# A change to a kernel

A Trainium2 kernel in raw Bass. Each change is traced through the code before it is run; then its result is given, and at the end why.

## The inputs

From the reference program:

~~~python
D_MODEL = 1024
BATCH = 1
SEQ = 1024
DEPTH = 2
DEC_BATCH = 1
DEC_SEQ = 32
PAST_LEN = 512
CHUNK = 64
N_A = DEPTH // 2
N_B = DEPTH - N_A
GLA_HEADS = 4
GLA_DK = D_MODEL // 2 // GLA_HEADS
GLA_DV = D_MODEL // GLA_HEADS
GLA_GATE_RANK = 16
GLA_TAU = 16.0
MLA_HEADS = 8
NOPE_DIM = 128
ROPE_DIM = 64
V_DIM = 128
Q_RANK = 512
KV_RANK = 256
ROPE_THETA = 10000.0
Q_BLOCK = 128
D_FF = 2816
CONV_W = 3
EPS = 1e-6
kernel_name = "yoco_gla_mla_convglu_stream_step"
_drawn_inputs = setup_inputs
def setup_inputs(seed: int = 0) -> dict:
    key = jax.random.key(seed)
    ks = iter(jax.random.split(key, 40))
    def nrm(shape, scale=1.0):
        return scale * jax.random.normal(next(ks), shape, jnp.float32)
    def gain(shape):
        return 1.0 + nrm(shape, 0.02)
    dk, dv = GLA_HEADS * GLA_DK, GLA_HEADS * GLA_DV
    return {
        "x_prompt": nrm((BATCH, SEQ, D_MODEL)),
        "x_sample": nrm((DEC_BATCH, DEC_SEQ, D_MODEL)),
        "state_gla": nrm((N_A, DEC_BATCH, GLA_HEADS, GLA_DK, GLA_DV)),
        "state_ffn_conv": nrm((DEPTH, DEC_BATCH, CONV_W - 1, D_FF)),
        "cache_mla_ckv": nrm((DEC_BATCH, PAST_LEN, KV_RANK)),
        "cache_mla_kpe": nrm((DEC_BATCH, PAST_LEN, ROPE_DIM)),
        "norm_mix": gain((DEPTH, D_MODEL)),
        "norm_ffn": gain((DEPTH, D_MODEL)),
        "w_ffn_in": nrm((DEPTH, D_MODEL, 2 * D_FF), D_MODEL ** -0.5),
        "ffn_conv_w": nrm((DEPTH, CONV_W, D_FF), CONV_W ** -0.5),
        "ffn_conv_b": nrm((DEPTH, D_FF), 0.02),
        "w_ffn_out": nrm((DEPTH, D_FF, D_MODEL), 0.5 * D_FF ** -0.5),
        "w_gla_in": nrm((N_A, D_MODEL, 2 * dk + 2 * dv), D_MODEL ** -0.5),
        "w_gla_a1": nrm((N_A, D_MODEL, GLA_GATE_RANK), D_MODEL ** -0.5),
        "w_gla_a2": nrm((N_A, GLA_GATE_RANK, dk), GLA_GATE_RANK ** -0.5),
        "b_gla_a": nrm((N_A, dk), 0.1),
        "gla_out_norm": gain((N_A, GLA_DV)),
        "w_gla_out": nrm((N_A, dv, D_MODEL), 0.5 * dv ** -0.5),
        "w_mla_dq": nrm((N_B, D_MODEL, Q_RANK), D_MODEL ** -0.5),
        "mla_q_norm": gain((N_B, Q_RANK)),
        "w_mla_uq": nrm((N_B, Q_RANK, MLA_HEADS * (NOPE_DIM + ROPE_DIM)), Q_RANK ** -0.5),
        "mla_qn_norm": gain((N_B, NOPE_DIM)),
        "mla_qp_norm": gain((N_B, ROPE_DIM)),
        "w_mla_out": nrm((N_B, MLA_HEADS * V_DIM, D_MODEL), 0.5 * (MLA_HEADS * V_DIM) ** -0.5),
        "kv_stream_norm": gain((D_MODEL,)),
        "w_mla_dkv": nrm((D_MODEL, KV_RANK + ROPE_DIM), D_MODEL ** -0.5),
        "mla_kv_norm": gain((KV_RANK,)),
        "w_mla_ukv": nrm((KV_RANK, MLA_HEADS * (NOPE_DIM + V_DIM)), KV_RANK ** -0.5),
        "mla_kn_norm": gain((NOPE_DIM,)),
        "mla_kp_norm": gain((ROPE_DIM,)),
    }
def setup_inputs(seed=0):
    import zlib
    import numpy as np
    out = dict(_drawn_inputs(seed))
    spreads = {}
    factors = {'cache_mla_kpe': 3.42,
     'ffn_conv_b': 6.778,
     'gla_out_norm': 8.0,
     'mla_q_norm': 8.0,
     'mla_qn_norm': 8.0,
     'mla_qp_norm': 30.233,
     'kv_stream_norm': 2.774,
     'mla_kv_norm': 3.056,
     'mla_kn_norm': 8.0,
     'mla_kp_norm': 9.134}
    for name, (base, spread) in spreads.items():
        noise = np.random.default_rng([zlib.crc32(name.encode()), seed]).standard_normal(out[name].shape)
        drawn = base * np.exp(spread * noise) if base else spread * noise
        out[name] = __import__('jax').numpy.asarray(drawn.astype(out[name].dtype))
    for name, factor in factors.items():
        out[name] = (out[name] * factor).astype(out[name].dtype)
    return out
~~~

## The kernel

This version passes the check below. Parts that the changes do not touch are left out, as marked.

~~~python
from contextlib import ExitStack
import numpy as np
import concourse.bass as bass
from concourse import mybir
F32 = mybir.dt.float32
F32R = mybir.dt.float32r
U32 = mybir.dt.uint32
ALU = mybir.AluOpType
ACT = mybir.ActivationFunctionType
AX = mybir.AxisListType
P = 128
D = 1024
KD = D // P
SEQ, DEC, PAST = 1024, 32, 512
T = SEQ + DEC
# ... lines 16 to 18 left out
GH, DK, DV, GRANK = 4, 128, 256, 16
# ... lines 20 to 23 left out
MH, NOPE, ROPE, QR, KVR = 8, 128, 64, 512, 256
NKEY = SEQ + PAST + DEC
# ... lines 26 to 28 left out
SCALE = float(NOPE + ROPE) ** -0.5
MASKED = -1e30
FF = 2816
NF = FF // P
# ... lines 33 to 43 left out
TOK = [(t * P, P) for t in range(NG)] + [(SEQ, DEC)]
R_MIX, R_FFN, R_KVS, R_GON, R_BA, R_QN, R_KVN, R_KN, R_QNN, R_QP, R_KP = \
# ... lines 46 to 48 left out
def constants():
# ... lines 50 to 61 left out
    pos = np.concatenate([np.arange(SEQ), PAST + np.arange(DEC)]).astype(np.float32)
# ... lines 63 to 67 left out
def build(nc, A, O):
    ctx = ExitStack()
    with ctx:
# ... lines 71 to 82 left out
        R = W + 4 * WC
        SM = R + 18272
# ... lines 85 to 88 left out
        par = at("par", [P, 4, P], SM + 3 * P + 448)
# ... lines 90 to 132 left out
        fg = [at(f"fg{i}", [P, T + 8], 6144 + i * (T + 8)) for i in range(2)]
        fc = at("fc", [P, T], R + 16896)
        sm = [at(f"sm{i}", [P, 2 + DEC], R + 16896 + T + i * (DEC + 8)) for i in range(2)]
        HB = HK * TH
        hflat = at("hflat", [P, 2 * KD * TH + KD * TH], R + HB)
        T_AT = {"T3": (R, R + HB), "T4": (R + 7 * HB, R + 2 * HB),
                "T1": (R + 6 * HB, R + 3 * HB), "T2": (R + 5 * HB, R + 4 * HB)}
# ... lines 140 to 147 left out
        GA_AT = [T_AT[n] for n in ("T2", "T2", "T1")]
# ... lines 149 to 222 left out
        SECOND = {"prod": ("z_mm", 12), "snap": ("z_ln", 24), "t_hi": ("b_exp", GH), "s_hi": ("o_root", NCH * GH),
                  "summed": ("z_min", 12), "t_sum": ("z_log", 12), "s_sum": ("z_scan", 12), "t_lo_dve": ("qb", GH),
# ... lines 225 to 230 left out
        def S(name):
            name = SECOND[name][0] if name in SECOND else name
            if name not in sems:
                sems[name] = ctx.enter_context(nc.semaphore(name))
            return sems[name]
        def apart(dve):
            dve.memset(scrap[:, :], 0.0)
        def chunk(c0, it=None, pairs=0):
            dyn = 0 if it is None else it * (2 * pairs)
            half = 0 if it is None else it * pairs
# ... lines 241 to 285 left out
        PIECES = [(0, 0, TC, 0), (1, 0, TC, TC), (2, 0, SEQ - 2 * TC, 2 * TC), (2, SEQ - 2 * TC, DEC, SEQ + 2)]
# ... lines 287 to 301 left out
        def norm_add_pool(pool, n, j, k):
# ... lines 303 to 309 left out
            pool.tensor_tensor(total, sq_row(n, ring_row(q, 0)) if k == 1 else total, sq_row(n, ring_row(q, k)),
                               ALU.add).then_inc(S("sq_added"), 1)
        def norm_act(act, n, m, blocks, split=None, first=0):
# ... lines 313 to 318 left out
            if split is not None:
# ... lines 320 to 335 left out
        def norm_root_act(act, n, j):
            act.wait_ge(S("sum_mm"), NCH * n + j + 1)
            root = ps[:, SUM_BANKS[j], 0:TC]
            act.activation(root, root, ACT.Ln, bias=epsc[:, 0:1], scale=1.0 / D).then_inc(S("norm_root"), 1)
            act.wait_ge(S("norm_root"), 2 * (NCH * n + j) + 1)
            act.activation(root, root, ACT.Exp, scale=-0.5).then_inc(S("norm_root"), 1)
# ... lines 342 to 353 left out
        def x_root_act(act, j):
            act.wait_ge(S("sum_mm"), j + 1)
            act.activation(ps[:, j, 0:TC], ps[:, j, 0:TC], ACT.Ln, bias=epsc[:, 0:1], scale=1.0 / D)\
               .then_inc(S("norm_root"), 1)
            act.wait_ge(S("norm_root"), 2 * j + 1)
            act.activation(ps[:, j, 0:TC], ps[:, j, 0:TC], ACT.Exp, scale=-0.5).then_inc(S("norm_root"), 1)
# ... lines 360 to 380 left out
        def norm_h_dve(dve, n, row, j, k):
# ... lines 382 to 384 left out
            if row is None:
                dve.tensor_tensor(h32[:, k, tc(j)], xT[:, k, tc(j)], root, ALU.mult).then_inc(S("h32"), 1)
                return
            dve.scalar_tensor_tensor(raw_row(n, j, k), like_raw(xT[:, k, tc(j)], n, j), par[:, 0, row + k:row + k + 1],
                                     like_raw(root, n, j), ALU.mult, ALU.mult).then_inc(S("h32"), 1)
# ... lines 390 to 399 left out
        def down_norm_dve(dve, before, n, m, row, banks, after=None, first=0):
            for i in range(first, KD * NCH):
# ... lines 402 to 407 left out
                if after is not None:
# ... lines 409 to 446 left out
        def down_pe(pe, c, before, a_hi, a_lo, bufs=None, ready=None, banks=C_BANKS,
# ... lines 448 to 452 left out
            for i in range(KD * NCH):
                m, j = tile_of(i, by_chunk)
                if ready is not None and m == 0:
# ... lines 456 to 462 left out
                if after is not None:
                    after(i)
        def down_add(dve, before, i, j, m, banks):
            dve.wait_ge(S("down_mm"), before + i + 1)
            dve.tensor_tensor(xT[:, m, tc(j)], xT[:, m, tc(j)], ps[:, banks[i % len(banks)], 0:TC], ALU.add)\
               .then_inc(S("down_added"), 1)
        def down_dve(dve, before, banks=C_BANKS, by_chunk=True):
# ... lines 470 to 495 left out
        ROWS = [m for pair in PAIRS for m in pair]
        LOADS = [("X11", 0), ("group", 0), ("X21", 0), ("T1", 0), ("T3", 0), ("T4", 0), ("X22", 0), ("T2", 0),
                 ("X11", 1), ("X21", 1), ("T2", 1), ("T1", 1), ("T3", 1), ("X22", 1), ("T4", 1), ("group", 1), ("group", 2)]
        LOW_DVE = [("X11", 0), ("X21", 0), ("T1", 0), ("T3", 0), ("X22", 0), ("T2", 0), ("T4", 0),
                   ("X11", 1), ("X21", 1), ("T2", 1), ("T1", 1), ("T3", 1), ("X22", 1), ("T4", 1)]
        LOW_POOL = [("group", 0), ("group", 1), ("group", 2)]
        PER = {"prod": (7, 7), "summed": (4, 7), "s_sum": (4, 4), "s_hi": (2, 4), "s_lo": (3, 4), "snap": (3, 0)}
        T_HIS, T_LOS, T_SUMS = 4 + len(LOADS), 4 + len(LOW_DVE), 4 + 4 * NT
        A_LOADS = len(LOADS)
        def cnt(name, layer, f, n):
            a, b = PER[name]
            return nth(name, layer * (a * NU + b * ND) + (a * (f - 1) if f < NF else a * NU + b * (f - NF)) + n)
# ... lines 508 to 513 left out
        def side(n, f):
            cols = slice(TH, TH + QB)
            if n == "S3" and f % 2:
                return fcr[:, QB:2 * QB], fc[:, 0:QB], fcr[:, 0:QB]
# ... lines 518 to 580 left out
        def sp_a_out(sp, layer, f):
            sp.wait_ge(S("glu"), NF * layer + f + 1)
# ... lines 583 to 586 left out
        def sp_block(sp, layer, name, part):
# ... lines 588 to 591 left out
            if name[0] == "T":
                sp.wait_ge(S("t_stored"), nth("t_stored", 16 * (NT * layer + 4 * part + 4)))
                src = A["s_t"][4 * part:4 * part + 4, :, ("T1", "T3", "T2", "T4").index(name), :].rearrange("q p t -> p q t")
# ... lines 595 to 619 left out
        def sp_ffn(sp, layer, c0, b0):
# ... lines 621 to 668 left out
            sp.wait_ge(S("conv"), NF * layer + NF - 1)
            sp_x_in(sp, layer, 2)
            sp_block(sp, layer, "T1", 0)
            sp.wait_ge(S("conv"), NF * (layer + 1))
            sp_x_in(sp, layer, 3)
            for name in ("T3", "T4", "X22"):
# ... lines 675 to 680 left out
            for f in range(NF, NF + ND):
                last = f == NF + ND - 1
                refill = f == NF + 3
                for n in range(1, 8):
                    if n in (2, 7) or refill or last and n in (3, 4):
                        prod(f, n)
                    if refill:
                        sp_block(sp, layer, ("X11", "X21", "T2", "T1", "T3", "X22", "T4")[n - 1], 1)
# ... lines 689 to 721 left out
        def pe_unit_ffn(pe, layer, c, f):
            slot = c[0]
            def w_in(n):
                return [v[:, n * QB:(n + 1) * QB] for v in (whi[slot], wlo[slot])]
            def w_extra(n):
                return [v[:, n * QB:(n + 1) * QB] for v in (s_hi[f % 2], s_lo[f % 2])]
            def x_part(k0, t0):
                return [lambda k, s, v=v: v[:, k0 + k, t0 + s * HH:t0 + (s + 1) * HH] for v in (hh, hl)]
            def t_part(n):
                return [lambda k, s, v=v: v[:, k, s * HH:(s + 1) * HH] for v in (t_hi[n], t_lo[n])]
            def p1():
                pe.wait_ge(S("w_lo"), c[1] + 1)
                if layer or f > 1:
                    pe.wait_ge(S("snap"), cnt("snap", layer, f, 0))
# ... lines 736 to 742 stand in the diff
            def p6():
                pe.wait_ge(S("s_lo"), cnt("s_lo", layer, f, 2 if f == 1 else 1))
                pe.wait_ge(S("snap"), cnt("snap", layer, f, 1))
                if f == 1:
                    pe.wait_ge(S("t_lo_dve"), nth("t_lo_dve", T_LOS * layer + 1))
                product(U_SUM, w_extra(0), t_part("T2"), True).then_inc(S("prod"), 1)
            def p5():
                pe.wait_ge(S("s_lo"), cnt("s_lo", layer, f, 3 if f == 1 else 2))
                if f == 1:
                    pe.wait_ge(S("t_lo_dve"), nth("t_lo_dve", T_LOS * layer + 2))
                else:
                    pe.wait_ge(S("summed"), cnt("summed", layer, f, 0))
                product(U_SIDE, w_in(2), t_part("T1")).then_inc(S("prod"), 1)
            def p7():
                pe.wait_ge(S("s_lo"), cnt("s_lo", layer, f, 3))
                pe.wait_ge(S("snap"), cnt("snap", layer, f, 2))
                if f == 1:
                    pe.wait_ge(S("t_lo_dve"), nth("t_lo_dve", T_LOS * layer + 3))
                product(U_SUM, w_extra(1), t_part("T3"), True).then_inc(S("prod"), 1)
            def p4():
                pe.wait_ge(S("summed"), cnt("summed", layer, f, 1))
                if f == 1:
                    pe.wait_ge(S("t_lo_dve"), nth("t_lo_dve", T_LOS * layer + 4))
# ... lines 766 to 772 stand in the diff
                    pe.wait_ge(S("summed"), cnt("summed", layer, f, 2))
                    product(U_SIDE, w_extra(2), x_part(HK, TH), True).then_inc(S("prod"), 1)
            products = {"P1": p1, "P2": p2, "P3": p3, "P4": p4, "P5": p5, "P6": p6, "P7": p7}
            for name in ORDER(f):
                products[name]()
        def pe_unit_down(pe, layer, c, f, b0):
            slot, first = c[0], (f - NF) % 4 == 0
            a, part = sum_bank(f), (f - NF) // 4
            def w_in(n):
                return [quarter(v, n, f) for v in (whi[slot], wlo[slot])]
            def w_extra(name):
                return [side(name, f)[i] for i in (0, 2)]
# ... lines 785 to 789 left out
            def p1():
                pe.wait_ge(S("w_lo"), c[1] + 1)
                low_ready("X11")
                if f > NF + 1:
                    pe.wait_ge(S("summed"), cnt("summed", layer, f - 2, 7))
                product(a, w_in(0), x_in("X11")).then_inc(S("prod"), 1)
            def p2():
# ... lines 797 to 799 left out
                else:
                    pe.wait_ge(S("summed"), cnt("summed", layer, f - 1, 7 if f == NF + 1 else 2))
                product(U_DOWN, w_in(1), x_in("X21")).then_inc(S("prod"), 1)
            def p6():
                low_ready("T2")
                pe.wait_ge(S("s_lo"), cnt("s_lo", layer, f, 1))
                pe.wait_ge(S("summed"), cnt("summed", layer, f, 1))
                product(a, w_extra("S2"), x_in("T2"), True).then_inc(S("prod"), 1)
            def p5():
                low_ready("T1")
                pe.wait_ge(S("s_lo"), cnt("s_lo", layer, f, 2))
                product(U_SIDE, w_in(2), x_in("T1")).then_inc(S("prod"), 1)
            def p7():
                low_ready("T3")
                pe.wait_ge(S("s_lo"), cnt("s_lo", layer, f, 3))
                pe.wait_ge(S("summed"), cnt("summed", layer, f, 4 if f == NF else 3))
                product(a, w_extra("S3"), x_in("T3"), True).then_inc(S("prod"), 1)
            def p3():
                low_ready("X22")
                pe.wait_ge(S("s_lo"), cnt("s_lo", layer, f, 4))
                pe.wait_ge(S("summed"), cnt("summed", layer, f, 3 if f == NF else 4))
                product(U_SIDE, w_extra("S4"), x_in("X22"), True).then_inc(S("prod"), 1)
            def p4():
                low_ready("T4")
                if f == NF:
                    pe.wait_ge(S("summed"), cnt("summed", layer, f, 2))
                    product(U_DOWN, w_in(3), x_in("T4")).then_inc(S("prod"), 1)
                else:
                    pe.wait_ge(S("summed"), cnt("summed", layer, f, 5))
# ... lines 829 to 832 left out
        def pe_down_first(pe, layer, c, before):
# ... lines 834 to 836 left out
            pe.wait_ge(S("snap"), cnt("snap", layer, NF, 0))
            for i in range(KD * NCH):
                m, j = ROWS[i // NCH], i % NCH
                if i == 2:
                    pe.wait_ge(S("summed"), cnt("summed", layer, NF, 0))
# ... lines 842 to 847 left out
        def pe_down_ffn(pe, layer, c, before, g, after=None, banks=C_BANKS):
# ... lines 849 to 851 left out
        def pe_ffn(pe, layer, c0, b0, n, m):
# ... lines 853 to 858 left out
            pe.wait_ge(S("summed"), cnt("summed", layer, NF + ND - 1, 6))
# ... lines 860 to 862 left out
        def act_ffn(act, layer, c0, m):
            st = par[:, 3, layer * 2 * NF:(layer + 1) * 2 * NF].rearrange("p (t f) -> p t f", t=2)
            def w_hi_in(f):
                slot, n, loads, _ = unit_chunk(c0, f)
                act.wait_ge(S(f"w_loaded{slot}"), 32 * loads)
                act.activation(whi[slot][:, 0:2 * QB], wraw[slot][:, 0:2 * QB], ACT.Copy).then_inc(S("w_hi"), 1)
            def w_hi_sums(f):
                slot = unit_chunk(c0, f)[0]
                act.wait_ge(S("s_sum"), cnt("s_sum", layer, f, 4))
                act.activation(s_hi[f % 2][:, :], s_raw[f % 2][:, :], ACT.Copy).then_inc(S("s_hi"), 1)
                act.activation(whi[slot][:, 2 * QB:], wraw[slot][:, 2 * QB:], ACT.Copy).then_inc(S("s_hi"), 1)
# ... lines 874 to 878 left out
            def gate_first():
                act.wait_ge(S("row_zeros"), layer + 1)
                act.wait_ge(S("gate_mm"), layer + 1)
                state_in(0)
                for j in range(NCH):
                    act.activation(fg[0][:, 2 + j * TC:2 + (j + 1) * TC], ps[:, A_BANKS[j], 0:TC], ACT.Copy)
                act.activation(sm[0][:, 2:2 + DEC], ps[:, A_BANKS[2], TC - DEC:TC], ACT.Copy).then_inc(S("gate_taken"), 1)
            def up_first():
                act.wait_ge(S("up_mm"), layer + 1)
                act.wait_ge(S("a_stored0"), nth("a_stored0", 16 * NFG * layer))
                act.activation(hf32[:, TH:TH + TC], ps[:, B_BANKS[0], 0:TC], ACT.Copy)
# ... lines 890 to 895 stand in the diff
                    act.wait_ge(S("row_zeros"), layer + 1)
                    act.wait_ge(S("conv"), NF * layer + f - 1)
                    state_in(f)
                if n == 2:
                    act.wait_ge(S(f"a_stored{f % 2}"), nth(f"a_stored{f % 2}", 16 * (NFG * layer + f // 2)))
                    if 3 <= f <= 2 * NT + 2:
                        q, last = (f - 3) // 2, 2 if f % 2 else 4
                        act.wait_ge(S("t_sum"), nth("t_sum", T_SUMS * layer + 4 + 4 * q + last))
                dst = a_rows(f)[:, 0, :] if n == 2 else fg[f % 2][:, 2 + n * TH:2 + (n + 1) * TH]
                if (f, n) == (2, 0):
                    dst = first_left
                act.activation(two_of(dst), two(U_SUM), ACT.Copy).then_inc(S("snap"), 1)
            def gelu(f):
                act.wait_ge(S("conv"), NF * layer + f + 1)
                act.activation(fc[:, :], fc[:, :], ACT.Gelu).then_inc(S("gelu"), 1)
# ... lines 911 to 925 left out
                sem, count = load_count(layer, LOADS.index(("group", g)))
                act.wait_ge(S(sem), nth(sem, count))
                act.activation(fahi[g][:, :, :], fa32[g][:, :, :], ACT.Copy).then_inc(S("t_hi"), 1)
            w_hi_in(1)
            w_hi_sums(1)
            t_high(1, "T1")
            gate_first()
            t_high(2, "T2")
            up_first()
            snap(1, 0)
            t_high(3, "T3")
# ... lines 937 to 954 stand in the diff
            a_high(0)
            snap(NF - 1, 2)
            block_hi("X21", 0)
            w_hi_in(NF)
            gelu(NF - 1)
            block_hi("T1", 0)
            side_hi(NF, "S2")
            w_hi_side(NF)
            side_hi(NF, "S3")
            side_hi(NF, "S4")
            for name in ("T3", "T4", "X22", "T2"):
                block_hi(name, 0)
            for f in range(NF + 1, NF + ND):
                w_hi_in(f)
                if f == NF + 4:
# ... lines 970 to 973 left out
                    block_hi("T1", 1)
                    w_hi_side(f)
                    block_hi("T3", 1)
# ... lines 977 to 989 left out
        def dve_ffn(dve, layer, c0, b0, m):
            cv = par[:, 1 + layer, :]
            def s_sums(f):
# ... lines 993 to 1005 left out
                if f == NF + 1:
                    dve.wait_ge(S("glu"), NF * (layer + 1))
                dve.tensor_tensor(s3, w[0], w[2], ALU.subtract).then_inc(S("s_sum"), 1)
                dve.wait_ge(S("s_sum"), cnt("s_sum", layer, f, 1))
                dve.tensor_tensor(w[2], w[2], w[3], ALU.add).then_inc(S("s_sum"), 1)
# ... lines 1011 to 1017 left out
            def pair_sum(q, name):
                f1, f2 = 2 * q + 1, 2 * q + 2
                n = ("T1", "T3", "T2", "T4").index(name)
                t1, t3, t2, t4 = [h32[:, k, TH:T] for k in range(HK)]
                k1, k2 = [[a_rows(f_)[:, b, :] for b in range(2)] for f_ in (f1, f2)]
                out, x, y = {"T1": (t1, k1[1], k1[0]), "T3": (t3, k2[1], k1[1]),
                             "T2": (t2, k2[1], t1), "T4": (t4, k2[0], t2)}[name]
                if name == "T1":
                    dve.wait_ge(S("t_stored"), nth("t_stored", 16 * (NT * layer + q)))
                    dve.wait_ge(S("glu"), NF * layer + f2 + 1)
                if name == "T4":
                    dve.wait_ge(S("t_sum"), nth("t_sum", T_SUMS * layer + 4 + 4 * q + 3))
                dve.tensor_tensor(out, x, y, ALU.subtract).then_inc(S("t_sum"), 1)
            def t_sum(name):
                x11, x21, x12, x22 = [t_raw[n] for n in ("T3", "T4", "T1", "T2")]
                if name == "T1":
# ... lines 1034 to 1040 left out
                elif name == "T3":
# ... lines 1042 to 1065 left out
            def gate_left(f):
                v = two_of(fg[f % 2][:, 2:2 + TH])
                dve.wait_ge(S("snap"), cnt("snap", layer, f, 1))
                dve.wait_ge(S("prod"), cnt("prod", layer, f, 2))
                if f == 2:
                    dve.wait_ge(S("conv"), NF * layer + 1)
                dve.tensor_tensor(v, two_of(first_left) if f == 2 else v, two(U_DOWN), ALU.add).then_inc(S("summed"), 1)
            def up_right(f):
                left, right = [two_of(a_rows(f)[:, n, :]) for n in range(2)]
                dve.wait_ge(S("snap"), cnt("snap", layer, f, 3))
                dve.tensor_tensor(right, left, two(U_SIDE), ALU.add).then_inc(S("summed"), 1)
            def up_left(f):
                left = two_of(a_rows(f)[:, 0, :])
                dve.wait_ge(S("prod"), cnt("prod", layer, f, ORDER(f).index("P4") + 1))
                dve.wait_ge(S("summed"), cnt("summed", layer, f, 3 if f == 1 else 2))
                dve.tensor_tensor(left, left, two(U_DOWN), ALU.add).then_inc(S("summed"), 1)
            def gate_right(f):
                v = two_of(fg[f % 2][:, 2 + TH:2 + T])
                if f == 1:
                    dve.wait_ge(S("snap"), cnt("snap", layer, f, 2))
                    dve.wait_ge(S("prod"), cnt("prod", layer, f, ORDER(f).index("P5") + 1))
                    dve.tensor_tensor(v, v, two(U_EARLY), ALU.add).then_inc(S("conv_step"), 1)
                    dve.wait_ge(S("conv_step"), STEPS(0))
                else:
                    dve.wait_ge(S("prod"), cnt("prod", layer, f, ORDER(f).index("P3") + 1))
                dve.tensor_tensor(v, v, two(U_SIDE), ALU.add).then_inc(S("summed"), 1)
            def STEPS(f):
                return 3 * (NF * layer + f) + layer + 1
            def conv(f, between=None):
                g, s_ = fg[f % 2], sm[f % 2]
                steps = STEPS(f)
                if f:
# ... lines 1098 to 1110 stand in the diff
                for n, col in enumerate((SEQ, T)):
                    dve.tensor_copy(sv[:, n, :, f:f + 1], g[:, col:col + 2])
                if between is not None:
                    between()
                dve.wait_ge(S("conv_step"), steps + 2)
                dve.scalar_tensor_tensor(fc[:, 0:SEQ], g[:, 0:SEQ], cv[:, f:f + 1], fc[:, 0:SEQ], ALU.mult, ALU.add)
                dve.wait_ge(S("conv_step"), steps + 3)
                dve.scalar_tensor_tensor(fc[:, SEQ:T], s_[:, 0:DEC], cv[:, f:f + 1], fc[:, SEQ:T],
                                         ALU.mult, ALU.add).then_inc(S("conv"), 1)
# ... lines 1120 to 1126 stand in the diff
                hi, raw, lo = xblock(name)
                wait_hi(dve, layer, name, part)
                dve.tensor_tensor(lo, raw, hi.bitcast(F32), ALU.subtract).then_inc(S("t_lo_dve"), 1)
            def side_lo(f, name):
                dve.wait_ge(S("s_hi"), cnt("s_hi", layer, f, {"S2": 1, "S3": 3, "S4": 4}[name]))
                hi, raw, lo = side(name, f)
                dve.tensor_tensor(lo, raw, hi.bitcast(F32), ALU.subtract).then_inc(S("s_lo"), 1)
            def x_ready(p):
                sem = f"x_back{p % 2}"
                dve.wait_ge(S(sem), nth(sem, 16 * (2 * layer + p // 2 + 1)))
            def into_x(f, n):
# ... lines 1138 to 1143 left out
                dve.wait_ge(S("summed"), cnt("summed", layer, f, n - 1))
                dve.wait_ge(S("prod"), cnt("prod", layer, f, n))
                for m, half, bank in places:
                    row = two_of(xT[:, PAIRS[p][m], half * TH:(half + 1) * TH])
                    last = dve.tensor_tensor(row, row, two(bank), ALU.add)
                last.then_inc(S("summed"), 1)
            def first_add(i):
# ... lines 1151 to 1154 left out
                dve.tensor_tensor(xT[:, m, tc(j)], xT[:, m, tc(j)], ps[:, FIRST_BANKS[i % 6], 0:TC], ALU.add)\
# ... lines 1156 to 1160 left out
            for i in range(2):
                last = dve.memset(fg[i][:, 0:2], 0.0)
            last.then_inc(S("row_zeros"), 1)
            s_sums(1)
            t_sum("T1")
# ... lines 1166 to 1168 left out
            t_sum("T3")
# ... lines 1170 to 1172 left out
            t_low("T1", 1)
            t_low("T3", 3)
            gate_left(1)
            t_low("T4", 4)
            s_sums(2)
            w_low_in(2)
            gate_right(1)
            up_right(1)
            up_left(1)
            conv(0)
            gate_left(2)
# ... lines 1184 to 1201 stand in the diff
                up_left(f)
                if f == NF - 1:
                    block_lo("X21", 0)
                if pair is not None:
                    pair_sum(pair, "T2")
                    pair_sum(pair, "T4")
                gate_right(f)
                if f < NF - 1:
                    conv(f)
            conv(NF - 1, lambda: first_adds(0, 1))
            first_adds(2, 3, 4, 5, 6)
            glu(NF - 1)
# ... lines 1214 to 1218 left out
            block_lo("T1", 0)
# ... lines 1220 to 1222 left out
            block_lo("T3", 0)
# ... lines 1224 to 1226 left out
            for f in range(NF, NF + ND):
# ... lines 1228 to 1242 left out
                if f == NF + 4:
                    block_lo("T1", 1)
                    into_x(f, 1)
                    block_lo("T3", 1)
# ... lines 1247 to 1335 left out
        def level_cols(hl_):
            return T if 2 * hl_ <= DEC else SEQ
# ... lines 1338 to 1370 left out
        def pe_gla_head(pe, h, banks, after=None):
# ... lines 1372 to 1387 left out
            def level(n_):
# ... lines 1389 to 1395 left out
                if 2 * hl_ <= DEC:
                    rhs = gqd[:, SEQ:T].rearrange("p (b u t) -> p b u t", u=2, t=hl_)[:, :, 1, :]
                    out_ = ps[0:DEC, C_BANKS[1], 0:DEC // 2].rearrange("p (b t) -> p b t", t=hl_)
# ... lines 1399 to 1411 left out
            pe.matmul(ps[0:DEC, C_BANKS[0], 0:DEC], gq[:, 1, SEQ:T], gq[:, 0, SEQ:T],
# ... lines 1413 to 1416 left out
            def r_unit(i, j, between=None):
# ... lines 1418 to 1424 left out
                for k in range(KD):
# ... lines 1426 to 1429 left out
                    if between is not None:
# ... lines 1431 to 1519 left out
        def act_gla_qk(act, n, i, j):
            act.wait_ge(S("qk_mm"), n)
            act.activation(gq[:, i, tc(j)], ps[:, (A_BANKS, B_BANKS)[i][j], 0:TC], ACT.Copy,
                           scale=DK ** -0.5 if i == 0 else 1.0).then_inc(S("qk_sb"), 1)
        def act_gla_decays(act, h, n_):
# ... lines 1525 to 1527 left out
            act.activation(v[:, :, hl_:2 * hl_], v[:, :, hl_:2 * hl_], ACT.Exp, scale=1.0 / TAU)
            act.activation(v[:, :, 0:hl_], v[:, :, 0:hl_], ACT.Exp, scale=-1.0 / TAU)\
               .then_inc(S("lvl_exp"), 1)
        def act_gla_start(act):
# ... lines 1532 to 1538 left out
            def z_abs(j, h):
# ... lines 1540 to 1542 left out
                act.activation(zab[h][:, tc(j)], ps[:, Z_BANKS[j][h], 0:TC], ACT.Abs,
                               bias=par[:, 0, R_BA + h:R_BA + h + 1]).then_inc(S("z_abs"), 1)
            def z_soft(j, h):
                u = GH * j + h
                act.wait_ge(S("z_abs"), u + 1)
                act.activation(zab[h][:, tc(j)], zab[h][:, tc(j)], ACT.Exp, scale=-1.0).then_inc(S("z_ln"), 1)
                act.wait_ge(S("z_ln"), 2 * u + 1)
                act.activation(zab[h][:, tc(j)], zab[h][:, tc(j)], ACT.Ln, bias=ones[:, 0:1]).then_inc(S("z_ln"), 1)
# ... lines 1551 to 1580 left out
        def act_gla_head(act, h, final=False):
# ... lines 1582 to 1596 left out
            act.activation(ge[:, :], ge[:, :], ACT.Exp, scale=1.0 / TAU).then_inc(S("end_exp"), 1)
# ... lines 1598 to 1600 left out
            act.activation(gqd[:, :], bh, ACT.Exp, scale=1.0 / TAU).then_inc(S("b_exp"), 1)
            act.activation(ebl[:, 0:NG], bh[:, 0:SEQ].rearrange("p (g t) -> p g t", t=GRP)[:, :, GRP - 1],
                           ACT.Exp, scale=1.0 / TAU)
            act.activation(ebl[:, NG:NG + 1], bh[:, T - 1:T], ACT.Exp, scale=1.0 / TAU).then_inc(S("end_b"), 1)
# ... lines 1605 to 1607 left out
            for i, (g0, ng, n) in enumerate(((0, 4, P), (4, 4, P), (8, 1, DEC))):
# ... lines 1609 to 1620 left out
            for r_ in range(6):
                vt, part = r_ // 3, r_ % 3
                t0, n = ((0, 512), (512, 512), (SEQ, DEC))[part]
# ... lines 1624 to 1629 left out
            for j in range(NCH):
                act.wait_ge(S("o_sum_mm"), h * NCH + j + 1)
                act.activation(gq[:, 0, tc(j)], ps[:, B_BANKS[j], 0:TC], ACT.Ln, bias=epsc[:, 0:1],
                               scale=1.0 / DV).then_inc(S("o_ln"), 1)
                act.wait_ge(S("o_ln"), h * NCH + j + 1)
                act.activation(gq[:, 0, tc(j)], gq[:, 0, tc(j)], ACT.Exp, scale=-0.5).then_inc(S("o_root"), 1)
# ... lines 1636 to 1668 left out
        def dve_gla_head(dve, h, final, between=None):
# ... lines 1670 to 1676 left out
            def lvl_qk(n_):
# ... lines 1678 to 1686 left out
                dve.tensor_tensor(blocks(gqd, hl_, n)[:, :, hl_:2 * hl_], blocks(gq[:, 0, :], hl_, n)[:, :, hl_:2 * hl_],
                                  e[:, :, hl_:2 * hl_], ALU.mult)
                dve.tensor_tensor(blocks(gkd, hl_, n)[:, :, 0:hl_], blocks(gq[:, 1, :], hl_, n)[:, :, 0:hl_],
                                  e[:, :, 0:hl_], ALU.mult).then_inc(S("lvl_qk"), 1)
            def lvl_P(n_):
# ... lines 1692 to 1695 left out
                if 2 * hl_ <= DEC:
                    dve.copy_predicated(
                        gP[0:DEC, SEQ:T].rearrange("p (b u t) -> p b u t", u=2, t=hl_)[:, :, 1, :],
                        m[0:DEC, 0:DEC // 2].rearrange("p (b t) -> p b t", t=hl_),
                        ps[0:DEC, C_BANKS[1], 0:DEC // 2].rearrange("p (b t) -> p b t", t=hl_))
# ... lines 1701 to 1708 left out
            for i in range(2):
                v = gP[:, 512 * i:512 * (i + 1)].rearrange("p (g t) -> p g t", t=P)
                last = dve.tensor_tensor(v, ps[:, C_BANKS[i], :].rearrange("p (g t) -> p g t", t=P),
                                         ident[:, :].rearrange("p (o t) -> p o t", o=1).broadcast_to([P, 4, P]),
                                         ALU.mult)
# ... lines 1714 to 1716 left out
            dve.tensor_tensor(gP[0:DEC, SEQ:T], ps[0:DEC, C_BANKS[0], 0:DEC], ident[0:DEC, 0:DEC], ALU.mult)\
               .then_inc(S("lvl_P"), 1)
            dve.wait_ge(S("lvl_P"), h * 9 + 2)
            for n_ in range(len(LEVELS)):
# ... lines 1721 to 1725 left out
                if between is not None:
                    between(n_)
            dve.wait_ge(S("lvl_qk"), h * 7 + 7)
            for v, b, n in ((ge[:, 0:SEQ], bh[:, 0:SEQ], GRP), (ge[:, SEQ:T], bh[:, SEQ:T], DEC)):
# ... lines 1730 to 1733 left out
            dve.tensor_tensor(ge[:, :], ge[:, :], gq[:, 1, :], ALU.mult).then_inc(S("kdec"), 1)
            dve.wait_ge(S("b_exp"), h + 1)
            dve.tensor_tensor(gqd[:, :], gqd[:, :], gq[:, 0, :], ALU.mult).then_inc(S("qb"), 1)
# ... lines 1737 to 1739 left out
            for g in range(NG + 1):
# ... lines 1741 to 1744 left out
                else:
                    dve.wait_ge(S("state"), h * 9 + g)
                    old = gS0[:, :] if g == NG else gS[:, g - 1, :]
                    dve.scalar_tensor_tensor(gS[:, g, :], old, ebl[:, g:g + 1], src, ALU.mult, ALU.add)\
                       .then_inc(S("state"), 1)
            for j in range(NCH):
                dve.wait_ge(S("o_root"), h * NCH + j + 1)
                for i in range(2):
                    last = dve.scalar_tensor_tensor(go[:, i, tc(j)], go[:, i, tc(j)],
                                                    par[:, 0, R_GON + i:R_GON + i + 1],
                                                    gq[:, 0, tc(j)], ALU.mult, ALU.mult)
                last.then_inc(S("o_normed"), 1)
            for j in range(NCH):
                dve.wait_ge(S("o_normed"), h * NCH + j + 1)
                dve.wait_ge(S("r_silu"), h * 6 + 4 + j)
                dve.tensor_tensor(go[:, :, tc(j)], go[:, :, tc(j)], gsr[:, :, tc(j)], ALU.mult)\
# ... lines 1761 to 1772 left out
        def dve_gla(dve):
# ... lines 1774 to 1777 left out
            def z_min(j, h):
                dve.wait_ge(S("z_abs"), GH * j + h + 1)
                dve.tensor_scalar(gb[:, h, tc(j)], ps[:, Z_BANKS[j][h], 0:TC],
                                  par[:, 0, R_BA + h:R_BA + h + 1], 0.0, ALU.add, ALU.min).then_inc(S("z_min"), 1)
# ... lines 1782 to 1786 left out
            def z_scan(j, h):
# ... lines 1788 to 1790 left out
                dve.tensor_tensor_scan(gb[:, h, scan_cols(j)], zcm[:, scan_cols(j)], gb[:, h, scan_cols(j)], 0.0,
                                       ALU.mult, ALU.add).then_inc(S("z_scan"), 1)
# ... lines 1793 to 1796 left out
            dve.tensor_copy(par[:, 0, 2 * KD:P], ps[:, 7, 2 * KD:P])
            dve.tensor_copy(par[:, 1:4, :], ps[:, 7, P:4 * P].rearrange("p (t c) -> p t c", c=P)).then_inc(S("par_sb"), 1)
# ... lines 1799 to 1831 left out
        def pool_gla_head(pool, h, final=False):
            split_parts(pool, gc(h, 2), range(8), 8)
            pool_split(pool, gc(h, 3), WC)
            for j in range(NCH):
                pool.wait_ge(S("o_sq"), h * 6 + 4 + j)
                pool.tensor_tensor(gq[:, 0, tc(j)], gq[:, 0, tc(j)], gq[:, 1, tc(j)], ALU.add).then_inc(S("o_pair"), 1)
# ... lines 1838 to 1843 left out
        def pool_gla(pool):
            def x_pairs(j):
                for i in range(KD // 2):
                    pool.wait_ge(S("sq0"), KD * j + 2 * i + 2)
                    pool.tensor_tensor(x_square(2 * i), x_square(2 * i), x_square(2 * i + 1), ALU.add)\
# ... lines 1849 to 1884 left out
        def scale_dve(dve, i, ks=range(KD)):
# ... lines 1886 to 1889 left out
            for k in ks:
                v = wraw[slot][:, k * n:(k + 1) * n]
                row = MLA_ROW[i] + k
                last = dve.tensor_scalar(v, v, par[:, 0, row:row + 1], None, ALU.mult)
# ... lines 1894 to 2061 left out
        def act_unit(act, i):
# ... lines 2063 to 2094 left out
            act.activation(sq_buf(p, kind, hp)[:, cols], src, ACT.Ln, bias=epsc[:, 0:1], scale=1.0 / rows)\
# ... lines 2096 to 2098 left out
        def act_root(act, i):
# ... lines 2100 to 2102 left out
            act.activation(sq_buf(p, kind, hp)[:, 0:width], sq_buf(p, kind, hp)[:, 0:width], ACT.Exp, scale=-0.5)\
               .then_inc(S("root"), 1)
        def dve_unit(dve, i):
            p, kind, hp, j = PREP[i]
            bank = unit_bank(i)
            if PREP[i] in HILO:
# ... lines 2109 to 2111 left out
                dve.tensor_tensor(square, raw, raw, ALU.mult).then_inc(S("sq_dve"), 1)
# ... lines 2113 to 2116 left out
            elif kind == "v":
# ... lines 2118 to 2123 left out
                else:
                    last = dve.tensor_copy(vst[0:DEC, :, 12:13, :], src[0:DEC, :, 0:1, :])
                last.then_inc(S("unit_dve"), 1)
            elif kind == "r":
# ... lines 2128 to 2131 left out
                dve.tensor_tensor(arp[:, :], ps[:, bank, 0:TC], cos[:, 1, tc(j)], ALU.mult).then_inc(S("unit_dve"), 1)
                dve.tensor_tensor(v, v, cos[:, 0, tc(j)], ALU.mult).then_inc(S("rope_cos"), 1)
                wait_taken(dve, PREP[i])
                dve.wait_ge(S("rope_cos"), p * NCH + j + 1)
                dve.tensor_tensor(v, v, arp[:, :], ALU.add).then_inc(S("rope_sum"), 1)
        def dve_norm(dve, i):
            p, kind, hp, j = PREP[i]
            if kind in ("ks", "qs", "ps") and j == LAST[kind]:
# ... lines 2140 to 2143 left out
                dve.scalar_tensor_tensor(buf[:, 0:width], buf[:, 0:width], par[:, 0, row:row + 1], sq[:, 0:width],
                                         ALU.mult, ALU.mult).then_inc(S("normed"), 1)
# ... lines 2146 to 2153 left out
        def load_v(sp, h):
# ... lines 2155 to 2157 left out
            sp.dma_start(av[h % 2][0:DEC, KT - 1, :], A["s_v"][h][0:DEC, n:n + P])\
# ... lines 2159 to 2163 left out
        def sp_prep(sp, p):
# ... lines 2165 to 2182 left out
            def v_out():
                wait_taken(sp, (p, "v", 0, 6))
                for hp in range(2):
                    sp.dma_start(A["s_v"][2 * p + hp][:, 0:(KT - 1) * P], vst[:, hp, 0:KT - 1, :].rearrange("p t v -> p (t v)"))\
                      .then_inc(S("v_left"), 16)
                    sp.dma_start(A["s_v"][2 * p + hp][0:DEC, (KT - 1) * P:KT * P], vst[0:DEC, hp, KT - 1, :])\
# ... lines 2189 to 2226 left out
        ATT = [(t * P, P, 0, P * (t + 1)) for t in range(NG)] + [(SEQ, DEC, SEQ, PAST + DEC)]
# ... lines 2228 to 2391 left out
        def act_att(act):
            for s in range(NS + 2):
# ... lines 2394 to 2403 left out
                if 1 <= s <= NS:
# ... lines 2405 to 2409 left out
                    for r_ in range(ROUNDS[s - 1]):
# ... lines 2411 to 2416 left out
                        if t == NG and r_ == ROUNDS[s - 1] - 1:
                            nt -= 1
                            act.activation(buf[0:DEC, i0 + nt, 0:m], ps[0:DEC, bank, nt * P:nt * P + m], ACT.Copy)
                        src = ps[:, bank, 0:nt * P].rearrange("p (k q) -> p k q", q=P)
                        act.activation(buf[:, i0:i0 + nt, 0:m], src[:, :, 0:m], ACT.Copy).then_inc(S("probsT"), 1)
                if s < NS:
# ... lines 2423 to 2429 left out
                    act.activation(aP[s % 2][0:m, 0:nk], flat[0:m, score_col(s):score_col(s) + nk], ACT.Exp,
                                   bias=nb[0:m, s % 2:s % 2 + 1], scale=SCALE,
# ... lines 2432 to 2455 left out
        def dve_att(dve):
            def add(s, place):
# ... lines 2458 to 2461 left out
            for s in range(NS + 2):
                if s < NS:
# ... lines 2464 to 2473 left out
                    dve.tensor_scalar(nb[0:m, two], mx[0:m, two], -SCALE, None, ALU.mult).then_inc(S("neg_max"), 1)
                if s == 1:
                    dve_norm(dve, AT_UNIT[(MP - 1, "qs", 0, 2)])
                add(s, 0)
# ... lines 2478 to 2485 left out
                if early:
                    add(s, 1)
                if s < NS:
# ... lines 2489 to 2493 left out
                    dve.tensor_scalar(aP[s % 2][0:m, 0:nk], aP[s % 2][0:m, 0:nk], rl[0:m, two],
                                      None, ALU.mult).then_inc(S("probs"), 1)
                if s == 1:
                    dve_norm(dve, len(PREP) - 1)
                if not early:
                    add(s, 1)
# ... lines 2500 to 2526 left out
        SWAPS = [(0, 512), (512, 512), (SEQ, DEC)]
# ... lines 2528 to 2637 left out
        def act_mla(act):
# ... lines 2639 to 2653 left out
            for j in range(NCH):
                last = act.activation(cqr[:, 0, tc(j)], ps[:, B_BANKS[j], 0:TC], ACT.Ln, bias=epsc[:, 0:1],
                                      scale=1.0 / KVR)
# ... lines 2657 to 2668 left out
            act.activation(cqr[:, 0, :], cqr[:, 0, :], ACT.Exp, scale=-0.5).then_inc(S("ckv_root"), 1)
            act.wait_ge(S("kpe_mm"), 2)
            for j in range(NCH):
                last = act.activation(kq[:, tc(j)], ps[:, A_BANKS[j], 0:TC], ACT.Ln,
                                      bias=epsc[:, 0:1], scale=1.0 / ROPE)
            last.then_inc(S("kpe_root"), 1)
            act.wait_ge(S("kpe_root"), 1)
            act.activation(kq[:, :], kq[:, :], ACT.Exp, scale=-0.5).then_inc(S("kpe_root"), 1)
# ... lines 2677 to 2711 left out
            def cq_root(j):
                root = cqs[:, 0, tc(j)]
                act.wait_ge(S("cq_mm"), 5 + j)
                act.activation(root, ps[:, CQ_SUM_BANKS[j], 0:TC], ACT.Ln, bias=epsc[:, 0:1], scale=1.0 / QR)\
                   .then_inc(S("cq_ln"), 1)
                act.wait_ge(S("cq_ln"), 2 * j + 1)
                act.activation(root, root, ACT.Exp, scale=-0.5).then_inc(S("cq_ln"), 1)
# ... lines 2719 to 2748 left out
        def dve_mla(dve):
# ... lines 2750 to 2759 left out
            for i in range(2):
                last = dve.scalar_tensor_tensor(cqr[:, 2 + i, :], cqr[:, 2 + i, :], par[:, 0, R_KVN + i:R_KVN + i + 1],
                                                cqr[:, 0, :], ALU.mult, ALU.mult)
            last.then_inc(S("ckv_normed"), 1)
            dve.wait_ge(S("kpe_root"), 2)
            dve.scalar_tensor_tensor(kpe[:, :], kpe[:, :], par[:, 0, R_KP:R_KP + 1],
                                     kq[:, :], ALU.mult, ALU.mult).then_inc(S("kpe_done"), 1)
            for part, (t0, n) in enumerate(SWAPS):
                dve.wait_ge(S("kpe_mm"), part + 3)
                dve.tensor_tensor(kq[:, t0:t0 + n], ps[:, C_BANKS[part % 2], 0:n],
                                  cos[:, 1, t0:t0 + n], ALU.mult).then_inc(S("kpe_done"), 1)
            dve.tensor_tensor(kpe[:, :], kpe[:, :], cos[:, 0, :], ALU.mult).then_inc(S("kpe_done"), 1)
            dve.wait_ge(S("kpe_done"), 5)
            dve.tensor_tensor(kpe[:, :], kpe[:, :], kq[:, :], ALU.add).then_inc(S("kpe_done"), 1)
# ... lines 2774 to 2782 left out
            for i in (1, 3):
                dve.wait_ge(S("cq_sb"), i + 1)
                dve.tensor_tensor(cqs[:, i, :], cqr[:, i, :], cqr[:, i, :], ALU.mult).then_inc(S("cq_sq_dve"), 1)
            def cq_norm(j):
                dve.wait_ge(S("cq_ln"), 2 * j + 2)
                for i in range(4):
                    dve.scalar_tensor_tensor(cqr[:, i, tc(j)], cqr[:, i, tc(j)], par[:, 0, R_QN + i:R_QN + i + 1],
                                             cqs[:, 0, tc(j)], ALU.mult, ALU.mult).then_inc(S("cq_normed"), 1)
# ... lines 2791 to 2815 left out
        def pool_mla(pool):
# ... lines 2817 to 2828 left out
            for j in range(NCH):
                for i in (0, 2):
                    pool.wait_ge(S("cq_sq"), i // 2 + 1)
                    pool.wait_ge(S("cq_sq_dve"), i // 2 + 1)
                    pool.tensor_tensor(cqs[:, i, tc(j)], cqs[:, i, tc(j)], cqs[:, i + 1, tc(j)], ALU.add)\
# ... lines 2834 to 2839 left out
        def sp_mla(sp):
# ... lines 2841 to 2865 left out
            sp.dma_start(O["ckv_sample"][0], ost[2][0:DEC, 2, 0:KVR]).then_inc(S("outs_left"), 16)
            sp.dma_start(O["kpe_sample"][0], ost[2][0:DEC, 2, KVR:CP]).then_inc(S("outs_left"), 16)
# ... lines 2868 to 2917 left out
        def _(sp):
# ... lines 2919 to 2976 left out
            for layer in range(2):
                for s_, name in enumerate(("ffn_prompt", "ffn_sample")):
                    sp.dma_start(O[name][layer, 0].rearrange("t (f p) -> (t f) p", p=P),
                                 css[s_ * 44:(s_ + 1) * 44, layer, :]).then_inc(S("y_left"), 16)
# ... lines 2981 to 3022 left out
        def _(dve):
# ... lines 3024 to 3034 left out
            dve.tensor_copy(par[:, 0, 0:2 * KD], ps[:, 3, 0:2 * KD]).then_inc(S("par_sb"), 1)
# ... lines 3036 to 3085 left out
OUTPUTS = [("y_prompt", (1, SEQ, D)), ("y_sample", (1, DEC, D)), ("gla_prompt", (1, 1, GH, DK, DV)),
           ("ffn_prompt", (2, 1, 2, FF)), ("ckv_prompt", (1, SEQ, KVR)), ("kpe_prompt", (1, SEQ, ROPE)),
           ("gla_sample", (1, 1, GH, DK, DV)), ("ffn_sample", (2, 1, 2, FF)),
           ("ckv_sample", (1, DEC, KVR)), ("kpe_sample", (1, DEC, ROPE))]
# ... lines 3090 to 3107 left out
~~~

## The check

Each version is built for the chip and then run in the instruction-level simulator with its race detector on. The run must end, and the outputs must be finite and agree with the reference within bounds. A version can fail by a data race, a semaphore race, a deadlock, NaN or inf, wrong values, a read of memory that it has not written, or a refusal by the build. The simulator fills memory that was never written with NaN and refuses most reads of bytes that still belong to an earlier tile.

## Change 1, to the kernel above

~~~diff
--- before.py
+++ after.py
@@ -736,7 +736,7 @@
                 product(U_SUM, w_in(0), x_part(0, 0)).then_inc(S("prod"), 1)
             def p2():
                 if f == 1:
-                    pe.wait_ge(S("gate_taken"), 2 * layer + 1)
+                    pe.wait_ge(S("gate_taken"), 4 * layer + 1)
                 else:
                     pe.wait_ge(S("summed"), cnt("summed", layer, f, -(f > 2)))
                 product(U_DOWN, w_in(1), x_part(HK, 0)).then_inc(S("prod"), 1)
@@ -766,7 +766,7 @@
                 product(U_DOWN, w_in(3), t_part("T4")).then_inc(S("prod"), 1)
             def p3():
                 if f == 1:
-                    pe.wait_ge(S("gate_taken"), 2 * layer + 2)
+                    pe.wait_ge(S("gate_taken"), 4 * layer + 2)
                     pe.wait_ge(S("s_lo"), cnt("s_lo", layer, f, 2))
                     product(U_EARLY, w_extra(2), x_part(HK, TH)).then_inc(S("prod"), 1)
                 else:
@@ -890,6 +890,16 @@
                 act.activation(middle(hf32, TH + TC, T - TC),
                                ps[:, B_BANKS[1], 0:TC].rearrange("p (a b) -> p a b", a=2), ACT.Copy)
                 act.activation(hf32[:, 2 * T - TC:2 * T], ps[:, B_BANKS[2], 0:TC], ACT.Copy).then_inc(S("gate_taken"), 1)
+            def conv_base(f):
+                if f:
+                    act.wait_ge(S("summed"), cnt("summed", layer, f, 2))
+                    act.wait_ge(S("glu"), NF * layer + f)
+                else:
+                    act.wait_ge(S("gate_taken"), 4 * layer + 1)
+                cv = par[:, 1 + layer, :]
+                act.activation(fc[:, :], fg[f % 2][:, 2:2 + T], ACT.Identity,
+                               bias=cv[:, f + 3 * NF:f + 3 * NF + 1],
+                               scale=cv[:, f + 2 * NF:f + 2 * NF + 1]).then_inc(S("gate_taken"), 1)
             def snap(f, n):
                 act.wait_ge(S("prod"), cnt("prod", layer, f, ORDER(f).index(("P1", "P6", "P7")[n]) + 1))
                 if n == (1 if f == 2 else 0):
@@ -937,18 +947,31 @@
             w_hi_in(2)
             t_high(4, "T4")
             snap(1, 1)
+            conv_base(0)
             snap(1, 2)
             w_hi_sums(2)
-            for f in range(2, NF):
+            snap(2, 0)
+            snap(2, 1)
+            gelu(0)
+            w_hi_in(3)
+            conv_base(1)
+            w_hi_sums(3)
+            snap(2, 2)
+            snap(3, 0)
+            gelu(1)
+            snap(3, 1)
+            gelu(2)
+            w_hi_in(4)
+            w_hi_sums(4)
+            snap(3, 2)
+            for f in range(4, NF):
                 snap(f, 0)
-                gelu(f - 1 if f > 2 else 0)
+                gelu(f - 1)
                 if f < NF - 1:
                     w_hi_in(f + 1)
                     snap(f, 1)
                     w_hi_sums(f + 1)
                     snap(f, 2)
-                if f == 2:
-                    gelu(1)
             act_split(act, group_chunk(c0, 0), WC)
             snap(NF - 1, 1)
             block_hi("X11", 0)
@@ -1098,13 +1121,14 @@
                     dve.wait_ge(S("summed"), cnt("summed", layer, f, 4))
                     dve.tensor_copy(s_[:, 2:2 + DEC], g[:, 2 + SEQ:2 + T])
                     dve.wait_ge(S("glu"), NF * layer + f)
+                if f < 2:
+                    dve.wait_ge(S("gate_taken"), 4 * layer + 3 + f)
                 else:
-                    dve.wait_ge(S("gate_taken"), 2 * layer + 1)
-                dve.tensor_scalar(fc[:, :], g[:, 2:2 + T], cv[:, f + 2 * NF:f + 2 * NF + 1],
-                                  cv[:, f + 3 * NF:f + 3 * NF + 1], ALU.mult, ALU.add).then_inc(S("conv_step"), 1)
-                dve.wait_ge(S("conv_step"), steps + 1)
+                    dve.tensor_scalar(fc[:, :], g[:, 2:2 + T], cv[:, f + 2 * NF:f + 2 * NF + 1],
+                                      cv[:, f + 3 * NF:f + 3 * NF + 1], ALU.mult, ALU.add).then_inc(S("conv_step"), 1)
+                    dve.wait_ge(S("conv_step"), steps + 1)
                 dve.scalar_tensor_tensor(fc[:, 0:SEQ], g[:, 1:1 + SEQ], cv[:, f + NF:f + NF + 1], fc[:, 0:SEQ],
-                                         ALU.mult, ALU.add).then_inc(S("conv_step"), 1)
+                                         ALU.mult, ALU.add).then_inc(S("conv_step"), 2 if f < 2 else 1)
                 dve.scalar_tensor_tensor(fc[:, SEQ:T], s_[:, 1:1 + DEC], cv[:, f + NF:f + NF + 1], fc[:, SEQ:T],
                                          ALU.mult, ALU.add).then_inc(S("conv_step"), 1)
                 sv = csv[:, layer, :].rearrange("p (s t f) -> p s t f", s=2, t=2)
@@ -1120,7 +1144,7 @@
             def glu(f):
                 dve.wait_ge(S("gelu"), NF * layer + f + 1)
                 if f == 0:
-                    dve.wait_ge(S("gate_taken"), 2 * layer + 2)
+                    dve.wait_ge(S("gate_taken"), 4 * layer + 2)
                 v = a_rows(f)
                 dve.tensor_tensor(v, v, fc[:, :].rearrange("p (b t) -> p b t", b=2), ALU.mult).then_inc(S("glu"), 1)
             def block_lo(name, part):
@@ -1184,18 +1208,22 @@
             glu(0)
             s_sums(3)
             up_right(2)
-            conv(1, lambda: (up_left(2), gate_right(2)))
+            up_left(2)
+            conv(1, lambda: gate_right(2))
             glu(1)
             conv(2)
             for f in range(3, NF):
                 gate_left(f)
                 glu(f - 1)
+                if f == 3:
+                    pair_sum(0, "T1")
+                    pair_sum(0, "T3")
                 if f < NF - 1:
                     s_sums(f + 1)
                 else:
                     block_lo("X11", 0)
                 pair = (f - 3) // 2 if f % 2 and f <= 2 * NT + 1 else None
-                if pair is not None:
+                if pair:
                     pair_sum(pair, "T1")
                     pair_sum(pair, "T3")
                 up_right(f)
~~~

### Trace

1. Hunks in order.
 - `pe_unit_ffn` p2 and p3: the `gate_taken` targets go from `2 * layer + 1/2` to `4 * layer + 1/2`.
 - `conv_base(f)`, new on ScalarE: reads `fg[f % 2][:, 2:2 + T]` and two `par` columns, writes `fc`, adds 1 to `gate_taken`.
 - ACT order: `conv_base(0)` after `snap(1, 1)`. Units 2 and 3 are unrolled with snaps, gelus and w_hi steps reordered. The loop starts at 4.
 - `conv(f)` for f < 2: the DVE `tensor_scalar` and its `conv_step` wait are dropped for a `gate_taken` wait. The next instruction adds 2.
 - `glu(0)`: target `4 * layer + 2`.
 - DVE order: `up_left(2)` leaves the lambda and precedes `conv(1)`. `pair_sum(0, "T1"/"T3")` precedes `s_sums(4)`.

2. `gate_taken` count. Per layer ACT adds one each in `gate_first`, `up_first`, `conv_base(0)` and `conv_base(1)`, which is four. Layer 0 reaches 1, 2, 3, 4 and layer 1 reaches 5, 6, 7, 8. PE p2 wants 1 and 5, p3 wants 2 and 6, `conv` wants `4 * layer + 3 + f`, that is 3, 4 and 7, 8. All increments come from one engine, whose queue is strict FIFO per the Trainium skill's TensorE page. The printed targets agree.

3. Operands of `conv_base`. Bias and scale are `[P, 1]` slices of `par` in SBUF; the ScalarE page allows per-partition pointers for both. `fc` and `fg` are SBUF tensors. Legal.

4. Can `conv_base` overwrite `fc` too early?
 - f = 0: it follows `snap(1, 1)`, which waits on `prod` of this layer's unit 1. PE reads of the previous layer's S3 area in `fc` come earlier in PE's in-order stream, and those products had waited for `s_lo`.
 - f = 1: `act.wait_ge(S("glu"), NF * layer + f)` is `glu(0)`, the last reader of `fc`.
 - `fg[1]` complete: unit 1 raises `summed` by `gate_left` (1), `gate_right` (2), `up_right` (3), `up_left` (4); the wait is on 2, so both halves are present.
 - f = 0: `fg[0]` comes from `gate_first` on ACT, covered by the wait on `4 * layer + 1`.

 These close.

5. Is `fg` reused too early? `snap(2, 1)` waits for `conv` 1 and `gate_left(2)` likewise; `conv(0)` itself waits for `conv_base(0)`. `snap(3, 0)` waits for `conv` 2. `snap(2, 0)` goes to `first_left`. Closed.

6. Deadlock through the new ACT order?
 - `conv_base(0)` needs only `gate_taken` 1. `snap(1, 2)` follows, so `up_right(1)`, `up_left(1)` and `conv(0)` can run.
 - `snap(2, 1)` needs P6 of unit 2 and `conv` 1, neither needing `gelu(0)` on a printed line.
 - `gelu(0)` lets `glu(0)` go, then `conv_base(1)`. `s_sums(3)` follows `glu(0)` on DVE, so `w_hi_sums(3)` proceeds.
 - `up_left(2)` needs P4 of unit 2, which needs `summed` 1 (`gate_left(2)`); nothing there needs `conv(1)`.
 - `snap(3, 0)` needs `conv` 2. `gate_right(2)` inside `conv(1)` needs P3, which needs `up_right(2)`, already past.
 - `snap(3, 1)` needs P6 of unit 3. P2 there waits for unit 2's third `summed`, `up_left(2)`. Should P4 precede it, `gate_left(3)` needs `glu(1)` and `conv(2)`, and `gelu(1)` is earlier on ACT.

 `ORDER` and the producer of `s_lo` are left out. No printed cycle.

7. `pair_sum` order. At f = 3, `pair` is 0, so `if pair:` skips and the new `f == 3` branch does T1 and T3; `pair is not None` still does T2 and T4. The `t_sum` sequence T1, T3, T2, T4 is kept. T1 waits for `glu` 3, which `glu(2)` just raised. `snap(3, 2)` wants `t_sum` 4 + 0 + 2, which are T1 and T3. At f = 5, `pair` is 1 and truthy. Closed.

8. `conv_step` arithmetic. In layer 0 `gate_right(1)` gives 1 = `STEPS(0)`. `conv(0)`: the prompt-half step adds 2 (3), the sample-half step adds 1 (4 = `STEPS(1)`). The wait on `steps + 2` cannot be met by the sample step alone, which gives one. `conv(2)` takes the old path from 7. Counts agree.

9. What else did the removed `tensor_scalar` and its wait order? For f = 1 the lines now run:
 - `dve.tensor_copy(s_[:, 2:2 + DEC], g[:, 2 + SEQ:2 + T])`, with no increment;
 - wait `glu` 1;
 - wait `gate_taken` 4;
 - the step on `fc[:, 0:SEQ]`, adding 2;
 - `dve.scalar_tensor_tensor(fc[:, SEQ:T], s_[:, 1:1 + DEC], ...)`.

 The last reads `sm[1]` columns 1 to 32; the copy writes columns 2 to 33. They overlap in 2 to 32. Before, `tensor_scalar` came after the copy and raised `conv_step`, and `wait_ge(S("conv_step"), steps + 1)` stood before the reader, so the copy had finished.

10. Does a remaining wait replace it? `glu` 1 was raised by `glu(0)`, before the copy. `gate_taken` 4 comes from `conv_base(1)`, whose own waits are `summed` 2 of unit 1 and `glu(0)`, again before the copy. Neither can follow the copy. The first wait that does is `steps + 2`, after the reader. So no semaphore orders this DVE write against this DVE read.

11. Is program order enough on VectorE? The VectorE page says its DRAIN does not make a same-engine read-after-write safe without a semaphore, though it reports that one intervening DVE op removed the stale reads it measured. One op does intervene here, so silicon might be right. A detector that orders accesses by semaphores gives no credit for that. The kernel points that way: `conv` waits for `steps + 2` before rereading `fc[:, 0:SEQ]` although another step and two copies intervene, and `s_sums` waits on its own `s_sum` before overwriting `w[2]`.

12. f = 0 lacks the hazard: no copy runs, and `sm[0]` is written by ACT before `gate_taken` 1. For f ≥ 2 the old wait remains. The third step's read of `s_[:, 0:DEC]` follows `steps + 3`. The fault is confined to `conv(1)`, in both layers.

13. Weighing. Counts, reuse of `fc` and `fg`, pair sums and the visible wait graph hold. The unordered pair on `sm[1]` in `conv(1)` is there on every schedule and met first in layer 0. The doubt is whether the detector accepts an intervening op as order. The forecast is a data race on `sm[1]`, between the `tensor_copy` and the sample-half step.

Verdict before the run: it fails with a data race (chance of passing: 20 in 100).

### Result

The version failed with a data race.

~~~text
RaceCondition: Single-core race (core 0)
READ(sm1_114) without proper synchronization with prior op WRITE(sm1_114) which is DVE instruction #558, but this READ is only synchronized with DVE instructions through #556.
Prior Instruction I-6531 : DVE TensorCopy wait:S[z_min]>=16 out=[dt.float32@sm1_114_set+2:[[34, 128], [1, 32]]] in=[dt.float32@fg1_111_set+1026:[[1064, 128], [1, 32]]] 
Current Instruction I-6535 : DVE TensorScalarPtr out=[dt.float32@fc_112_set+1024:[[1056, 128], [1, 32]]] in=[dt.float32@sm1_114_set+1:[[34, 128], [1, 32]], dt.float32@par_63_set+151:[[512, 128], [1, 1]], dt.float32@fc_112_set+1024:[[1056, 128], [1, 32]]] op0=AluOpType.mult reverse0=False op1=AluOpType.add reverse1=False apply_transpose=False is_tensor_scalar_addr=False is_scalar_tensor_tensor=True is_tensor_tensor_scan=False negate_second_output=False  update:S[conv_step]++1
~~~

## Trying a fix

Steps 9 to 11 found it: DVE instruction #558 is the layer-0 `tensor_copy` into `sm[1]` (`z_min` 16 is `summed` 4), and the reader, synchronized only through #556, is the sample-half step of `conv(1)`. The copy needs its own `conv_step` increment, waited for before that step.

~~~diff
--- before.py
+++ after.py
@@ -1120,8 +1120,12 @@
                 if f:
                     dve.wait_ge(S("summed"), cnt("summed", layer, f, 4))
-                    dve.tensor_copy(s_[:, 2:2 + DEC], g[:, 2 + SEQ:2 + T])
+                    copied = dve.tensor_copy(s_[:, 2:2 + DEC], g[:, 2 + SEQ:2 + T])
+                    if f == 1:
+                        copied.then_inc(S("conv_step"), 1)
                     dve.wait_ge(S("glu"), NF * layer + f)
                 if f < 2:
                     dve.wait_ge(S("gate_taken"), 4 * layer + 3 + f)
+                    if f:
+                        dve.wait_ge(S("conv_step"), steps + 1)
                 else:
                     dve.tensor_scalar(fc[:, :], g[:, 2:2 + T], cv[:, f + 2 * NF:f + 2 * NF + 1],
@@ -1129,5 +1133,5 @@
                     dve.wait_ge(S("conv_step"), steps + 1)
                 dve.scalar_tensor_tensor(fc[:, 0:SEQ], g[:, 1:1 + SEQ], cv[:, f + NF:f + NF + 1], fc[:, 0:SEQ],
-                                         ALU.mult, ALU.add).then_inc(S("conv_step"), 2 if f < 2 else 1)
+                                         ALU.mult, ALU.add).then_inc(S("conv_step"), 1 if f else 2)
                 dve.scalar_tensor_tensor(fc[:, SEQ:T], s_[:, 1:1 + DEC], cv[:, f + NF:f + NF + 1], fc[:, SEQ:T],
                                          ALU.mult, ALU.add).then_inc(S("conv_step"), 1)
~~~

In layer 0 `conv(1)` enters at 4; the copy raises `conv_step` to 5, the wait is for 5, and the two steps give 6 and 7, which is `STEPS(2)`. `conv(0)` still adds 2 and 1, and later units are unchanged. The wait needs only an earlier DVE instruction, so no cycle arises. The risk is a second race among the reordered ACT steps, hidden by the first and resting on left-out lines. Chance of passing: 83 in 100.

The patched version passed the check.

The pass confirms that the copy's own increment and the wait for it satisfy the detector, and that the reordered ACT steps hid no second race; the patched version was not run on a chip. The patch cures the fault. The Identity step stays on ScalarE, and DVE gives up only the chance to run `conv(1)`'s prompt step before the copy completes. `conv(0)` has no copy to mend.

## Why change 1 failed

The deciding rule, from the message, is that program order on DVE does not count as synchronization: a DVE read of bytes that an earlier DVE instruction wrote needs a semaphore wait that can only be met after that write, or an explicit drain between the two. Before the change, `tensor_scalar` came after the copy and raised `conv_step`, and the wait for `steps + 1` stood before the reader. The VectorE page reports that one intervening DVE op removed such stale reads, and the prompt step intervenes here, so likely only the checker objects.

The trace in hindsight. The trace's forecast was right. Steps 9 and 10 decided it: the removed wait had ordered the copy, and neither remaining wait before the reader can follow it. The result settles step 11's doubt: an intervening op earns no credit from the detector. Step 6 leaned on the left-out `ORDER` and `s_lo` producer, and step 4 took layer 0's earlier use of the `fc` bytes unseen. The patched version keeps the new `gate_taken` counts and the ACT order and passes, so neither deadlocks there.

To carry over. When an instruction moves to another engine, check which earlier write on the old engine its increment and wait also covered, and test each remaining wait for whether it can follow that write.
